# PSUM bank plan: a paired two-bank "B" tile for attention scores, three "A" banks, a new rotation for the projections, and program order on the neighborhood-attention score matmuls

A Trainium2 kernel in Tile, reviewed for correctness before it was run.

## The reference

~~~python
import math
import jax, jax.numpy as jnp
from jax import lax
import numpy as np
D_MODEL = 1024
BATCH = 1
SEQ = 256
DEPTH = 2
CTX_LEN = 256
GRID_W = 64
MLA_HEADS = 8
MLA_NOPE = 64
MLA_ROPE = 32
MLA_V = 64
MLA_QK = MLA_NOPE + MLA_ROPE
Q_LORA = 768
KV_LORA = 256
NA_HEADS = 8
NA_DIM = 64
NA_KH = 8
NA_KW = 16
D_FF = 4 * D_MODEL
N_BRANCH = 2
ROPE_BASE = 10000.0
ROPE_PAIRS = MLA_ROPE // 4
EPS = 1e-6
Q_BLOCK = 128
OFF_CQ = N_BRANCH * D_MODEL
OFF_CKV = OFF_CQ + Q_LORA
OFF_KR = OFF_CKV + KV_LORA
OFF_NA = OFF_KR + MLA_ROPE
IN_COLS = OFF_NA + 3 * NA_HEADS * NA_DIM
kernel_name = "hybrid_mla_natten_dit_trunk"
def rms_norm(x, g):
    xf = x.astype(jnp.float32)
    y = xf * lax.rsqrt(jnp.mean(xf * xf, axis=-1, keepdims=True) + EPS)
    return (y * g.astype(jnp.float32)).astype(x.dtype)
def modulate(h, shift, scale):
    return h * (1 + scale) + shift
def rope_half(x, ang):
    m = x.shape[-1] // 2
    x1, x2 = x[..., :m], x[..., m:]
    cos = jnp.cos(ang).astype(x.dtype)
    sin = jnp.sin(ang).astype(x.dtype)
    return jnp.concatenate([x1 * cos - x2 * sin, x1 * sin + x2 * cos], axis=-1)
def rope_2d(x, ang_r, ang_c):
    half = x.shape[-1] // 2
    return jnp.concatenate([rope_half(x[..., :half], ang_r), rope_half(x[..., half:], ang_c)], axis=-1)
def mixer_proj(h, w_in, g_qa, w_uq, g_kva, w_ukv, g_mq, g_mk, g_nq, g_nk):
    b_, s_ = h.shape[0], h.shape[1]
    p = h @ w_in
    gate_logits = p[..., :OFF_CQ]
    c_q = p[..., OFF_CQ:OFF_CKV]
    c_kv = p[..., OFF_CKV:OFF_KR]
    k_r = p[..., OFF_KR:OFF_NA]
    na = p[..., OFF_NA:].reshape(b_, s_, 3, NA_HEADS, NA_DIM)
    mq = (rms_norm(c_q, g_qa) @ w_uq).reshape(b_, s_, MLA_HEADS, MLA_QK)
    kv = (rms_norm(c_kv, g_kva) @ w_ukv).reshape(b_, s_, MLA_HEADS, MLA_NOPE + MLA_V)
    k_nope, mv = kv[..., :MLA_NOPE], kv[..., MLA_NOPE:]
    k_rope = jnp.broadcast_to(k_r[:, :, None, :], (b_, s_, MLA_HEADS, MLA_ROPE))
    mk = jnp.concatenate([k_nope, k_rope], axis=-1)
    mq = rms_norm(mq, g_mq)
    mk = rms_norm(mk, g_mk)
    nq = rms_norm(na[:, :, 0], g_nq)
    nk = rms_norm(na[:, :, 1], g_nk)
    nv = na[:, :, 2]
    return gate_logits, mq, mk, mv, nq, nk, nv
def dense_attention(q, k, v):
    scale = 1.0 / math.sqrt(q.shape[-1])
    s = jnp.einsum("bqhd,bkhd->bhqk", q, k).astype(jnp.float32) * scale
    p = jax.nn.softmax(s, axis=-1).astype(v.dtype)
    return jnp.einsum("bhqk,bkhe->bqhe", p, v)
def blocked_attention(q, k, v):
    b_, s_, h_, d_ = q.shape
    nb = s_ // Q_BLOCK
    qb = jnp.moveaxis(q.reshape(b_, nb, Q_BLOCK, h_, d_), 1, 0)
    ob = lax.map(lambda blk: dense_attention(blk, k, v), qb)
    return jnp.moveaxis(ob, 0, 1).reshape(b_, s_, h_, v.shape[-1])
def neighborhood_attention(q, k, v, k_ctx, v_ctx, rpb):
    b_, s_, h_, d_ = q.shape
    rows = s_ // GRID_W
    kh = min(NA_KH, rows)
    kw = NA_KW
    scale = 1.0 / math.sqrt(d_)
    to_grid = lambda t: t.reshape(b_, rows, GRID_W, h_, d_).transpose(1, 0, 3, 2, 4)
    q_g, k_g, v_g = to_grid(q), to_grid(k), to_grid(v)
    cols = jnp.arange(GRID_W)
    c_start = jnp.clip(cols - kw // 2, 0, GRID_W - kw)
    col_idx = c_start[:, None] + jnp.arange(kw)[None, :]
    dc_idx = col_idx - cols[:, None] + (NA_KW - 1)
    rpb_cols = rpb[:, :, dc_idx]
    def row_fn(args):
        q_r, r = args
        r_start = jnp.clip(r - kh // 2, 0, rows - kh)
        k_rows = lax.dynamic_slice_in_dim(k_g, r_start, kh, axis=0)
        v_rows = lax.dynamic_slice_in_dim(v_g, r_start, kh, axis=0)
        k_win = k_rows[:, :, :, col_idx]
        v_win = v_rows[:, :, :, col_idx]
        dr_idx = r_start + jnp.arange(kh) - r + (NA_KH - 1)
        bias = jnp.transpose(jnp.take(rpb_cols, dr_idx, axis=1), (0, 2, 1, 3))
        s_win = jnp.einsum("bhqd,ibhqjd->bhqij", q_r, k_win).astype(jnp.float32) * scale
        s_win = (s_win + bias.astype(jnp.float32)).reshape(b_, h_, GRID_W, kh * kw)
        s_ctx = jnp.einsum("bhqd,bkhd->bhqk", q_r, k_ctx).astype(jnp.float32) * scale
        p = jax.nn.softmax(jnp.concatenate([s_win, s_ctx], axis=-1), axis=-1).astype(v.dtype)
        p_win = p[..., :kh * kw].reshape(b_, h_, GRID_W, kh, kw)
        p_ctx = p[..., kh * kw:]
        return (jnp.einsum("bhqij,ibhqjd->bhqd", p_win, v_win)
                + jnp.einsum("bhqk,bkhd->bhqd", p_ctx, v_ctx))
    o = lax.map(row_fn, (q_g, jnp.arange(rows)))
    return o.transpose(1, 0, 3, 2, 4).reshape(b_, s_, h_ * d_)
def gated_merge(gate_logits, y_mla, y_na, w_mla_o, w_na_o, w_out):
    g = jax.nn.sigmoid(gate_logits.astype(jnp.float32)).astype(y_mla.dtype)
    y = g[..., :D_MODEL] * (y_mla @ w_mla_o) + g[..., D_MODEL:] * (y_na @ w_na_o)
    return y @ w_out
def squared_relu_mlp(h, w_ff1, w_ff2):
    return jnp.square(jax.nn.relu(h @ w_ff1)) @ w_ff2
def _normal(key, shape, scale):
    return jax.random.normal(key, shape, jnp.float32) * scale
def setup_inputs(seed: int = 0) -> dict:
    key = jax.random.key(seed)
    ks = jax.random.split(key, 24)
    L = DEPTH
    gain = lambda k, n: 1.0 + _normal(k, (L, n), 0.1)
    return {
        "x": _normal(ks[0], (BATCH, SEQ, D_MODEL), 1.0),
        "c": _normal(ks[1], (BATCH, D_MODEL), 1.0),
        "ctx": _normal(ks[2], (BATCH, CTX_LEN, D_MODEL), 1.0),
        "c_ctx": _normal(ks[3], (D_MODEL,), 1.0),
        "w_ada": _normal(ks[4], (L, D_MODEL, 6 * D_MODEL), D_MODEL ** -0.5),
        "b_ada": _normal(ks[5], (L, 6 * D_MODEL), 0.02),
        "g_attn": gain(ks[6], D_MODEL),
        "w_in": _normal(ks[7], (L, D_MODEL, IN_COLS), D_MODEL ** -0.5),
        "g_qa": gain(ks[8], Q_LORA),
        "w_uq": _normal(ks[9], (L, Q_LORA, MLA_HEADS * MLA_QK), Q_LORA ** -0.5),
        "g_kva": gain(ks[10], KV_LORA),
        "w_ukv": _normal(ks[11], (L, KV_LORA, MLA_HEADS * (MLA_NOPE + MLA_V)), KV_LORA ** -0.5),
        "g_mla_q": gain(ks[12], MLA_QK),
        "g_mla_k": gain(ks[13], MLA_QK),
        "g_na_q": gain(ks[14], NA_DIM),
        "g_na_k": gain(ks[15], NA_DIM),
        "rpb": _normal(ks[16], (L, NA_HEADS, 2 * NA_KH - 1, 2 * NA_KW - 1), 0.1),
        "w_mla_o": _normal(ks[17], (L, MLA_HEADS * MLA_V, D_MODEL), (MLA_HEADS * MLA_V) ** -0.5),
        "w_na_o": _normal(ks[18], (L, NA_HEADS * NA_DIM, D_MODEL), (NA_HEADS * NA_DIM) ** -0.5),
        "w_out": _normal(ks[19], (L, D_MODEL, D_MODEL), D_MODEL ** -0.5),
        "g_mlp": gain(ks[20], D_MODEL),
        "w_ff1": _normal(ks[21], (L, D_MODEL, D_FF), D_MODEL ** -0.5),
        "w_ff2": _normal(ks[22], (L, D_FF, D_MODEL), D_FF ** -0.5),
    }
def reference(x, c, ctx, c_ctx, w_ada, b_ada, g_attn, w_in, g_qa, w_uq, g_kva, w_ukv,
              g_mla_q, g_mla_k, g_na_q, g_na_k, rpb, w_mla_o, w_na_o, w_out,
              g_mlp, w_ff1, w_ff2):
    b_, s_, _ = x.shape
    l_ = ctx.shape[1]
    t = jnp.arange(s_)
    inv_freq = ROPE_BASE ** (-jnp.arange(ROPE_PAIRS, dtype=jnp.float32) / ROPE_PAIRS)
    ang_r = ((t // GRID_W).astype(jnp.float32)[:, None] * inv_freq)[:, None, :]
    ang_c = ((t % GRID_W).astype(jnp.float32)[:, None] * inv_freq)[:, None, :]
    silu_c = jax.nn.silu(c)
    silu_ctx = jax.nn.silu(c_ctx)
    x_lat, x_ctx = x, ctx
    for l in range(DEPTH):
        last = l == DEPTH - 1
        mod_lat = (silu_c @ w_ada[l] + b_ada[l])[:, None, :]
        mod_ctx = silu_ctx @ w_ada[l] + b_ada[l]
        sh1, sc1, gt1, sh2, sc2, gt2 = jnp.split(mod_lat, 6, axis=-1)
        csh1, csc1, cgt1, csh2, csc2, cgt2 = jnp.split(mod_ctx, 6, axis=-1)
        proj_w = (w_in[l], g_qa[l], w_uq[l], g_kva[l], w_ukv[l],
                  g_mla_q[l], g_mla_k[l], g_na_q[l], g_na_k[l])
        h_c = modulate(rms_norm(x_ctx, g_attn[l]), csh1, csc1)
        gl_c, mq_c, mk_c, mv_c, nq_c, nk_c, nv_c = mixer_proj(h_c, *proj_w)
        h = modulate(rms_norm(x_lat, g_attn[l]), sh1, sc1)
        gl, mq, mk, mv, nq, nk, nv = mixer_proj(h, *proj_w)
        mq = jnp.concatenate([mq[..., :MLA_NOPE], rope_2d(mq[..., MLA_NOPE:], ang_r, ang_c)], axis=-1)
        mk = jnp.concatenate([mk[..., :MLA_NOPE], rope_2d(mk[..., MLA_NOPE:], ang_r, ang_c)], axis=-1)
        y_mla = blocked_attention(mq, jnp.concatenate([mk_c, mk], axis=1),
                                  jnp.concatenate([mv_c, mv], axis=1)).reshape(b_, s_, MLA_HEADS * MLA_V)
        y_na = neighborhood_attention(nq, nk, nv, nk_c, nv_c, rpb[l])
        x_lat = x_lat + gt1 * gated_merge(gl, y_mla, y_na, w_mla_o[l], w_na_o[l], w_out[l])
        if not last:
            y_mla_c = dense_attention(mq_c, mk_c, mv_c).reshape(b_, l_, MLA_HEADS * MLA_V)
            y_na_c = dense_attention(nq_c, nk_c, nv_c).reshape(b_, l_, NA_HEADS * NA_DIM)
            x_ctx = x_ctx + cgt1 * gated_merge(gl_c, y_mla_c, y_na_c, w_mla_o[l], w_na_o[l], w_out[l])
            h2_c = modulate(rms_norm(x_ctx, g_mlp[l]), csh2, csc2)
            x_ctx = x_ctx + cgt2 * squared_relu_mlp(h2_c, w_ff1[l], w_ff2[l])
        h2 = modulate(rms_norm(x_lat, g_mlp[l]), sh2, sc2)
        x_lat = x_lat + gt2 * squared_relu_mlp(h2, w_ff1[l], w_ff2[l])
    return x_lat
_drawn_inputs = setup_inputs
def setup_inputs(seed=0):
    import zlib
    import numpy as np
    out = dict(_drawn_inputs(seed))
    spreads = {}
    factors = {'g_attn': 3.37,
     'g_qa': 8.0,
     'g_kva': 3.461,
     'g_mla_q': 8.0,
     'g_mla_k': 8.0,
     'g_na_q': 8.0,
     'g_na_k': 8.0,
     'rpb': 8.0}
    for name, (base, spread) in spreads.items():
        noise = np.random.default_rng([zlib.crc32(name.encode()), seed]).standard_normal(out[name].shape)
        drawn = base * np.exp(spread * noise) if base else spread * noise
        out[name] = __import__('jax').numpy.asarray(drawn.astype(out[name].dtype))
    for name, factor in factors.items():
        out[name] = (out[name] * factor).astype(out[name].dtype)
    return out
~~~

## The kernel before

This version passed the check below.

Parts that the change does not touch are left out, as marked.

~~~python
from contextlib import ExitStack
import concourse.bass as bass
import concourse.tile as tile
from concourse import mybir
from concourse._compat import with_exitstack
F32 = mybir.dt.float32
F32R = mybir.dt.float32r
AF = mybir.ActivationFunctionType
ALU = mybir.AluOpType
AX = mybir.AxisListType.X
D = 1024
KD = 8
DEPTH = 2
LC = 256
LX = 256
TT = LC + LX
GW = 64
ROWS = LX // GW
NH = 8
NOPE = 64
RD = 32
HD = 64
QK = NOPE + RD
QL = 768
KVL = 256
DFF = 4096
OFF_CQ = 2 * D
OFF_CKV = OFF_CQ + QL
OFF_KR = OFF_CKV + KVL
OFF_NA = OFF_KR + RD
RW = 31
RPB = 15 * RW
EPS = 1e-6
NRAW, NHL, NTMP = 5, 3, 5
NG0 = 6
CQ = ((0,1,2),(3,4,5),())
NSP = (4, 4, 4)
QSC = float(QK) ** -0.5
NSC = float(HD) ** -0.5
@with_exitstack
def trunk(ctx: ExitStack, tc, t):
    nc = tc.nc
    PSUM = bass.MemoryType.PSUM
    const = ctx.enter_context(tc.tile_pool(name="const", bufs=1))
    wp = ctx.enter_context(tc.tile_pool(name="w", bufs=1))
    act = ctx.enter_context(tc.tile_pool(name="act", bufs=1))
    sp = ctx.enter_context(tc.tile_pool(name="sp", bufs=1))
    pp = ctx.enter_context(tc.tile_pool(name="pp", bufs=1, space=PSUM))
    BANKS = {"A": 2, "B": 3, "C": 2, "D": 1}
    def ps(tag):
        return pp.tile([128, 512], F32, tag="ps" + tag, name="ps" + tag, bufs=BANKS[tag])
    cyc = [0]
    def psx():
        cyc[0] += 1
        return ps("ABCBABC"[cyc[0] % 7])
    ident = const.tile([128, 128], F32, name="ident")
    nc.sync.dma_start(out=ident, in_=t["ident"])
    rev = const.tile([128, 128], F32, name="rev")
    wmask = const.tile([128, GW], F32, name="wmask")
    ropec = const.tile([128, 2, 2, RD], F32, name="ropec")
    ropeq = const.tile([128, DEPTH, 2, 2, RD], F32, name="ropeq")
    gqr = const.tile([128, DEPTH, RD], F32, name="gqr")
    gkr = const.tile([128, DEPTH, RD], F32, name="gkr")
    gcm = const.tile([QK, DEPTH], F32, name="gcm")
    gcn = const.tile([128, DEPTH], F32, name="gcn")
    def bc(ap2d):
        return bass.AP(tensor=ap2d.tensor, offset=ap2d.offset, ap=[[0, 128]] + list(ap2d.ap))
    ones = const.tile([128, 4], F32, name="ones")
    nc.vector.memset(ones[:, 0:1], 1.0 / D)
    nc.vector.memset(ones[:, 1:2], 1.0 / QL)
    nc.vector.memset(ones[:, 2:3], 1.0 / KVL)
    nc.vector.memset(ones[:, 3:4], 1.0)
    mhalf = const.tile([128, 1], F32, name="mhalf")
    nc.vector.memset(mhalf, -0.5)
    NPR = 48 + 8 + 8 + 6 + 2
    prow = [const.tile([NPR, 128], F32, name=f"prow{l}") for l in range(DEPTH)]
    crow = const.tile([16, 128], F32, name="crow")
    pT = const.tile([128, DEPTH, NPR], F32, name="pT")
    cT = const.tile([128, 16], F32, name="cT")
    xT_d = tc.dram_tile([128, KD, TT], F32, name="xT_d")
    g_d = tc.dram_tile([128, 16, TT], F32, name="g_d")
    def mm3(out, sh, sl, mh, ml, first, last):
        nc.tensor.matmul(out, sh, mh, start=first, stop=False)
        nc.tensor.matmul(out, sh, ml, start=False, stop=False)
        nc.tensor.matmul(out, sl, mh, start=False, stop=last)
    def raw_tile():
        return wp.tile([128, 1024], F32, tag="raw", name="raw", bufs=NRAW)
    def hl_tile():
        hi = wp.tile([128, 1024], F32R, tag="whi", name="whi", bufs=NHL)
        lo = wp.tile([128, 1024], F32R, tag="wlo", name="wlo", bufs=NHL)
# ... lines 91 to 93 left out
    def wraw(w, k0, kc, c0, cols, alt=None):
        raw = v3(alt() if alt else raw_tile(), kc, cols)
        nc.sync.dma_start(
            out=raw,
# ... lines 98 to 106 left out
    def proj_a(w, k0, kc, f0, nf, moves, cols, evac, bank=None):
        mh, ml = moves
        N = cols.stop - cols.start
        per = 8 // kc
        for f in range(0, nf, per):
            raw = wraw(w, k0, kc, (f0 + f) * 128, per * 128)
            h, lo = wsplit(raw, kc, per * 128)
            for j in range(per):
                fs = slice(j * 128, (j + 1) * 128)
                o = (ps(bank[(f + j) % len(bank)]) if bank else psx())[:, :N]
                for k in range(kc):
                    mm3(o, h[:, k, fs], lo[:, k, fs], mh(k)[:, cols], ml(k)[:, cols], k == 0, k == kc - 1)
# ... lines 119 to 122 left out
    def step(n=1):
        while n and side:
            if next(side[0], side) is side:
                side.pop(0)
            else:
                n -= 1
    def rsqrt(dst, src):
# ... lines 130 to 134 left out
    silu = const.tile([128, KD, 32], F32, name="silu")
    modT = [const.tile([128, 48, 2], F32, name=f"modT{l}") for l in range(DEPTH)]
    A1 = [const.tile([128, KD, 2], F32, name=f"A1_{l}") for l in range(DEPTH)]
    A2 = [const.tile([128, KD, 2], F32, name=f"A2_{l}") for l in range(DEPTH)]
    G1 = [const.tile([128, KD, 2], F32, name=f"G1_{l}") for l in range(DEPTH)]
    def mod_use(l, j, f, n, m):
        if j in (1, 4):
            go = 48 if j == 1 else 56
            A = (A1 if j == 1 else A2)[l]
            nc.vector.scalar_tensor_tensor(
# ... lines 145 to 149 left out
    def ada_unit(l, j, f, bank="C", alt=None, defer=False, n=2):
        c0 = j * 8 + f
        o = ps(bank)
        for r in range(2):
            raw = wraw(t["w_ada"][l], r * 4, 4, c0 * 128, n * 128, alt)
            for g in range(4):
                k = r * 4 + g
                nc.tensor.matmul(
                    o[32 * g:32 * g + 32, :n * 128], silu[:, k], raw[:, g],
                    start=(r == 0), stop=(r == 1),
                    tile_position=(0, 32 * g),
                )
        s = sp.tile([128, 256], F32, tag="ada", name="ada", bufs=2)
        nc.scalar.activation(out=s[:, :n * 128], in_=o[:, :n * 128], func=AF.Copy)
        def second():
            o2 = ps(bank)
            for b in range(n):
                nc.tensor.transpose(o2[:, b * 128:(b + 1) * 128], s[:, b * 128:(b + 1) * 128], ident)
            m = modT[l][:, c0:c0 + n, :]
            nc.vector.tensor_reduce(
# ... lines 170 to 174 left out
            mod_use(l, j, f, n, m)
        if not defer:
            return second()
        ada_late.append(second)
    ada_late = []
    def ada_side(parts, acc):
        for l, j in parts:
            a = acc()
            for k in range(KD):
                raw = wraw(t["w_ada"][l], k, 1, j * D, D)[:, 0]
                for z in range(2):
                    sc = silu[:, k, z:z + 1]
                    if k == 0:
                        nc.vector.tensor_scalar(out=a[:, z], in0=raw, scalar1=sc, scalar2=None, op0=ALU.mult)
                    else:
                        nc.vector.scalar_tensor_tensor(out=a[:, z], in0=raw, scalar=sc, in1=a[:, z],
                                                       op0=ALU.mult, op1=ALU.add)
                yield
            o = ps("C")
            for g in range(4):
                nc.tensor.matmul(o[32 * g:32 * g + 32, :], ones[:, 3:4].to_broadcast([128, 32]),
                                 a[:, g // 2, g % 2 * 512:g % 2 * 512 + 512], start=True, stop=True,
                                 tile_position=(0, 32 * g))
            s = sp.tile([128, TT], F32, tag="tmp", name="ada", bufs=NTMP)
            nc.scalar.activation(out=s, in_=o, func=AF.Copy)
            yield
            o = ps("C")
            for b in range(4):
                nc.tensor.transpose(o[:, b * 128:(b + 1) * 128], s[:, b * 128:(b + 1) * 128], ident)
            m = modT[l][:, j * 8:j * 8 + 8, :]
            o = o.rearrange("p (b z h i) -> p z h b i", b=4, z=2, h=2)[:, :, :, :, 0]
# ... lines 206 to 210 left out
    def r_tok(acc, T, col):
        nt = T // 128
        o = ps("D")
        for i in range(nt):
            nc.tensor.matmul(o[:, i:i + 1], acc[:, i * 128:(i + 1) * 128], ones[:, col:col + 1],
                             start=True, stop=True)
        ms = sp.tile([128, 4], F32, tag="ms", name="ms", bufs=2)
        nc.vector.tensor_scalar(out=ms[:, :nt], in0=o[:, :nt], scalar1=EPS, scalar2=None, op0=ALU.add)
        r = sp.tile([128, 4], F32, tag="rt", name="rt", bufs=4)
        rsqrt(r[:, :nt], ms[:, :nt])
        return r
    def r_bcast(r, T, bank="D"):
        o = ps(bank)
        for i in range(T // 128):
            nc.tensor.matmul(o[:, i * 128:(i + 1) * 128], r[:, i:i + 1].to_broadcast([128, 128]), ident,
                             start=True, stop=True)
        return o
    def sumsq(xT, T):
        acc = sp.tile([128, TT], F32, tag="acc", name="acc", bufs=2)
        for k in range(KD):
            sq = sp.tile([128, TT], F32, tag="tmp", name="sq", bufs=NTMP)
            if k == 0:
                nc.scalar.activation(out=acc[:, :T], in_=xT[:, k, :], func=AF.Square)
            else:
                nc.scalar.activation(out=sq[:, :T], in_=xT[:, k, :], func=AF.Square)
                nc.vector.tensor_tensor(out=acc[:, :T], in0=acc[:, :T], in1=sq[:, :T], op=ALU.add)
        return acc
    def norm_apply(k, xT, R, A, SH, hh, hl, streams):
        T = streams[-1][1].stop
        u = sp.tile([128, TT], F32, tag="tmp", name="u", bufs=NTMP)
# ... lines 241 to 248 left out
    def atile(tag, T=TT, dt=F32R, n=8):
        a = act.tile([128, 4096], dt, tag=tag, name=tag, bufs=2 if tag in "hG" else 1)
# ... lines 251 to 257 left out
    def rows_t(l):
        o = ps("D")
        nc.tensor.transpose(o[:, :NPR], prow[l], ident[:NPR, :NPR])
        nc.vector.tensor_copy(pT[:, l, :], o[:, :NPR])
    warm = const.tile([128, 1], F32, name="warm")
# ... lines 263 to 266 left out
    xpool = pre_ctx.enter_context(tc.tile_pool(name="pre", bufs=1))
    xT = xpool.tile([128, KD, TT], F32, name="xT")
    gcm2 = xpool.tile([NOPE, DEPTH], F32, name="gcm2")
    gcn2 = xpool.tile([128, DEPTH], F32, name="gcn2")
    xrow = act.tile([128, 4096], F32, tag="G", name="xrow", bufs=2).rearrange("p (i d) -> p i d", i=4)
    for i in range(4):
        src = t["ctx"] if i < 2 else t["x"]
        nc.sync.dma_start(out=xrow[:, i], in_=src[0, (i % 2) * 128:(i % 2 + 1) * 128, :])
    load_rows(0, nc.scalar)
    o = ps("D")
    nc.tensor.transpose(o[:, :16], crow, ident[:16, :16])
    nc.vector.tensor_copy(cT, o[:, :16])
    nc.vector.memset(silu, 0.0)
    e = const.tile([128, 16], F32, name="e")
# ... lines 281 to 283 left out
    for z in range(2):
        cs = slice(8 - 8 * z, 16 - 8 * z)
        nc.vector.tensor_tensor(out=silu[:, :, z], in0=cT[:, cs], in1=e[:, cs], op=ALU.mult)
    rows_t(0)
    def late_consts():
# ... lines 289 to 292 left out
        dma(out=gcm[0:NOPE, :], in_=t["g_mla_q"][:, 0:NOPE].rearrange("l d -> d l"))
        dma(out=gcm2, in_=t["g_mla_k"][:, 0:NOPE].rearrange("l d -> d l"))
        for z in (0, HD):
            dma(out=gcn[z:z + HD, :], in_=t["g_na_q"].rearrange("l d -> d l"))
            dma(out=gcn2[z:z + HD, :], in_=t["g_na_k"].rearrange("l d -> d l"))
        dma(out=rev, in_=t["rev"])
        dma(out=wmask, in_=t["wmask"])
        load_rows(1, nc.gpsimd)
        keep, v = tc.keep_in_program_order, nc.vector
        keep(v.memset(gcm[NOPE:QK, :], 1.0))
        keep(v.tensor_scalar(out=gqr, in0=gqr, scalar1=QSC, scalar2=None, op0=ALU.mult))
        keep(v.scalar_tensor_tensor(out=gcm[0:NOPE], in0=gcm[0:NOPE], scalar=QSC, in1=gcm2, op0=ALU.mult, op1=ALU.mult))
        keep(v.scalar_tensor_tensor(out=gcn, in0=gcn, scalar=NSC, in1=gcn2, op0=ALU.mult, op1=ALU.mult))
        for l in range(DEPTH):
            keep(v.tensor_tensor(out=ropeq[:, l].rearrange("p a b d -> p (a b) d"),
                                 in0=ropec.rearrange("p a b d -> p (a b) d"),
                                 in1=gqr[:, l, :].unsqueeze(1).to_broadcast([128, 4, RD]), op=ALU.mult))
    def load_xT(k):
        o = ps("ABBABBAB"[k])
        for i in range(4):
            nc.tensor.transpose(o[:, i * 128:(i + 1) * 128], xrow[:, i, k * 128:(k + 1) * 128], ident)
        if k % 2:
            nc.vector.tensor_copy(xT[:, k, :], o)
        else:
            nc.scalar.activation(out=xT[:, k, :], in_=o, func=AF.Copy)
    for k in range(KD):
        load_xT(k)
    ss0 = const.tile([128, 4], F32, name="ss0")
    for i in range(4):
        junk = xpool.tile([128, D], F32, tag="junk", name="junk", bufs=1)
        nc.scalar.activation(out=junk, in_=xrow[:, i], func=AF.Square, accum_out=ss0[:, i:i + 1])
    nc.vector.tensor_scalar(out=ss0, in0=ss0, scalar1=1.0 / D, scalar2=EPS, op0=ALU.mult, op1=ALU.add)
    r0 = sp.tile([128, 4], F32, tag="rt", name="rt", bufs=4)
    r0_ins = rsqrt(r0, ss0)
    R0p = r_bcast(r0, TT, "A")
    R0 = sp.tile([128, TT], F32, tag="acc", name="R0", bufs=2)
    nc.vector.tensor_copy(R0, R0p)
    spare = act.tile([128, 6144], F32, tag="M", name="spare", bufs=1).rearrange("p (i n) -> p i n", i=6)
    nalt = [0]
    def alt():
        nalt[0] += 1
        return spare[:, nalt[0] % 6]
    both = [(0, slice(0, LC)), (1, slice(LC, TT))]
    fill = []
    def filler(n, bank="C"):
        flush()
        for _ in range(min(n, len(fill))):
            ada_unit(*fill.pop(0), bank, None, True)
    def rms_x(xT, T, n):
        n = min(n, len(fill))
        left = list(range(6))
        if n:
            sp_ = act.tile([128, 6144], F32, tag="M", name="spare", bufs=1).rearrange("p (i n) -> p i n", i=6)
        done = [0]
        def unit():
            pend = list(ada_late)
            ada_late.clear()
            if done[0] < n:
                done[0] += 1
                ada_unit(*fill.pop(0), "C", lambda: sp_[:, left.pop(0)] if left else raw_tile(), True)
            for p in pend:
                p()
# ... lines 355 to 359 left out
        R = r_bcast(r, T)
# ... lines 361 to 363 left out
    def flush():
        while ada_late:
            ada_late.pop(0)()
    for l in range(DEPTH):
        last = l == DEPTH - 1
        c_lat = slice(LC, TT)
        c_all = slice(0, TT)
        c_q = c_lat if last else c_all
        TQ = c_q.stop - c_q.start
        q0 = c_q.start // 128
        nq = TQ // 128
        w_in = t["w_in"][l]
        SH1, SH2, GT2 = modT[l][:, 0:8, :], modT[l][:, 24:32, :], modT[l][:, 40:48, :]
        if l == 0:
            R = R0
        else:
            R = rms_x(xT, TT, NSP[2])
        hh, hl = atile("h"), atile("h")
        cqp = [ps(b) for b in "AABBBC"]
        groups = ((0, 1), (1, 1), (2, 2), (4, 2), (6, 2)) if l == 0 else ((0, 2), (2, 2), (4, 2), (6, 2))
        def ada2(gi):
            if l == 0 and gi < len(groups):
                k, n = groups[gi]
                ada_unit(0, 1, k, "C", alt, n=n)
                ada_unit(0, 0, k, "D", alt, n=n)
        ada2(0)
        for gi, (k0, n) in enumerate(groups):
            ks = range(k0, k0 + n)
            raws = [wraw(w_in, k, 1, OFF_CQ, QL) for k in ks]
            ada2(gi + 1)
            for k, raw in zip(ks, raws):
                norm_apply(k, xT, R, A1[l], SH1, hh, hl, both)
                wh, wl = wsplit(raw, 1, QL)
                for f in range(6):
                    fs = slice(f * 128, (f + 1) * 128)
                    mm3(cqp[f][:, :TQ], wh[:, 0, fs], wl[:, 0, fs], hh[:, k, c_q], hl[:, k, c_q],
                        k == 0, k == KD - 1)
        if l == 0:
# ... lines 402 to 408 left out
        ap = ap_ctx.enter_context(tc.tile_pool(name=f"attn{l}", bufs=1))
        ch, cl = atile("G"), atile("G")
        def lat_evac(f, g, src, cols, acc, first):
            n = cols.stop - cols.start
            sq = acc if first else sp.tile([128, TT], F32, tag="tmp", name="sq", bufs=NTMP)
            nc.scalar.activation(out=sq[:, :n], in_=src, func=AF.Square)
            if not first:
                nc.vector.tensor_tensor(out=acc[:, :n], in0=acc[:, :n], in1=sq[:, :n], op=ALU.add)
            nc.scalar.activation(out=ch[:, f, cols], in_=src, func=AF.Copy, scale=g)
            nc.vector.scalar_tensor_tensor(out=cl[:, f, cols], in0=src, scalar=g,
                                           in1=ch[:, f, cols].bitcast(F32), op0=ALU.mult, op1=ALU.subtract)
        acck = sp.tile([128, TT], F32, tag="acc", name="acck", bufs=2)
        def ckv_evac(f, o):
            lat_evac(6 + f, pT[:, l, 70 + f:71 + f], o, c_all, acck, f == 0)
        mqk = act.tile([128, 6144], F32, tag="M", name="mqk", bufs=1)
        mqk = mqk.rearrange("p (t h d) -> p t h d", t=8, h=NH)
        mq, mk = mqk[:, 0:4], mqk[:, 4:8]
        mv = ap.tile([128, 4, NH, HD], F32, tag="v", name="mv", bufs=1)
        kr = ap.tile([128, 4, RD], F32, tag="kr", name="kr", bufs=1)
        krs = ap.tile([128, 4], F32, tag="krs", name="krs", bufs=1)
        def proj_b(load, nk, act_h, act_l, toks, N, evac):
            tiles = [load(i) for i in range(nk)]
            total = sum(len(x[2]) for x in tiles)
            for p0 in range(0, len(toks), 2):
                pair = toks[p0:p0 + 2]
                outs = [ps("A")[:, :N] for _ in pair]
                n = 0
                for wh, wl, ks in tiles:
                    for j, k in enumerate(ks):
                        for o, tk in zip(outs, pair):
                            cs = slice(tk * 128, (tk + 1) * 128)
                            mm3(o, act_h(k)[:, cs], act_l(k)[:, cs], wh[:, j], wl[:, j], n == 0, n == total - 1)
                        n += 1
                for o, tk in zip(outs, pair):
                    evac(tk, o)
        H = lambda k: hh[:, k]
# ... lines 445 to 451 left out
        def small(tag, n=8, bufs=4):
            return sp.tile([128, n], F32, tag=tag, name=tag, bufs=bufs)
        def sqt():
            return sp.tile([128, TT], F32, tag="tmp", name="sq", bufs=NTMP)
# ... lines 456 to 462 left out
        def hstat(name):
            return ap.tile([128, 4, NH], F32, name=name)
        def rope(z, tab, lt, n):
            a = sp.tile([128, 256], F32, tag="ro", name="ro", bufs=2)[:, :n * RD].rearrange("p (h d) -> p h d", h=n)
            b = sp.tile([128, 256], F32, tag="ro", name="ro", bufs=2)[:, :n * RD].rearrange("p (h d) -> p h d", h=n)
            cs = tab[:, lt, 0, :].unsqueeze(1).to_broadcast([128, n, RD])
            sn = tab[:, lt, 1, :].unsqueeze(1).to_broadcast([128, n, RD])
            nc.gpsimd.tensor_tensor(out=a, in0=z, in1=cs, op=ALU.mult)
            nc.gpsimd.tensor_tensor(out=b, in0=z, in1=sn, op=ALU.mult)
            for half in range(2):
# ... lines 473 to 477 left out
        def kr_evac(_, o):
            z = sp.tile([128, TT], F32, tag="tmp", name="krT", bufs=NTMP)
            nc.scalar.activation(out=z[:RD, :], in_=o[:RD, :], func=AF.Copy)
            krT.append(z)
        krT = []
        def kr_tok():
            z = krT[0]
            o2 = ps("D")
            for tk in range(4):
                nc.tensor.transpose(o2[:, tk * RD:(tk + 1) * RD], z[:RD, tk * 128:(tk + 1) * 128], ident[:RD, :RD])
            o2 = o2[:, :4 * RD].rearrange("p (t d) -> p t d", t=4)
            sq = sqt()[:, :4 * RD].rearrange("p (t d) -> p t d", t=4)
# ... lines 490 to 495 left out
        accq = sp.tile([128, TT], F32, tag="acc", name="accq", bufs=2)
        def ckv_kr_evac(f, o):
            for q in CQ[f]:
                lat_evac(q, pT[:, l, 64 + q:65 + q], cqp[q][:, :TQ], c_q, accq, q == CQ[0][0])
            (ckv_evac if f < 2 else kr_evac)(f, o)
        proj_a(w_in, 0, KD, OFF_CKV // 128, 3, (H, Lo), c_all, ckv_kr_evac, "CDC")
        rq = r_tok(accq, TQ, 1)
        rk = r_tok(acck, TT, 2)
        def gate_evac(f, o):
            g = sp.tile([128, TT], F32, tag="tmp", name="g", bufs=NTMP)
# ... lines 506 to 566 left out
        def qk_tile():
            return ap.tile([128, 512], F32R, tag="qk", name="qk", bufs=8)
        def split_ps(hi, lo, src, g=None):
            if g is None:
                nc.scalar.activation(out=hi, in_=src, func=AF.Copy)
                nc.vector.tensor_tensor(out=lo, in0=src, in1=hi.bitcast(F32), op=ALU.subtract)
            else:
                nc.scalar.activation(out=hi, in_=src, func=AF.Copy, scale=g)
                nc.vector.scalar_tensor_tensor(out=lo, in0=src, scalar=g, in1=hi.bitcast(F32),
                                               op0=ALU.mult, op1=ALU.subtract)
        def prep_mla(h):
            o = ps("C")
            for tk in range(q0, 4):
                nc.tensor.transpose(o[:QK, tk * 128:(tk + 1) * 128], mq[:, tk, h, :], ident)
            qh, ql = qk_tile(), qk_tile()
            split_ps(qh[:QK, c_q], ql[:QK, c_q], o[:QK, c_q], gcm[:, l:l + 1])
            o = ps("C")
            for tk in range(4):
                nc.tensor.transpose(o[:QK, tk * 128:(tk + 1) * 128], mk[:, tk, h, :], ident)
            kh, kl = qk_tile(), qk_tile()
            split_ps(kh[:QK, :], kl[:QK, :], o[:QK, :])
            return qh, ql, kh, kl, h
        def score_mla(o, p, tk, K):
            qh, ql, kh, kl, _ = p
            cs = slice(tk * 128, (tk + 1) * 128)
            mm3(o, qh[:QK, cs], ql[:QK, cs], kh[:QK, :K], kl[:QK, :K], True, True)
        def prep_na(hp):
            cs = slice(2 * hp * HD, (2 * hp + 2) * HD)
            o = ps("C")
            for tk in range(q0, 4):
                nc.tensor.transpose(o[:, tk * 128:(tk + 1) * 128], nqk[:, tk, cs], rev if tk >= 2 else ident)
            qh, ql = qk_tile(), qk_tile()
            split_ps(qh[:, c_q], ql[:, c_q], o[:, c_q], gcn[:, l:l + 1])
            o = ps("C")
            for tk in range(4):
                nc.tensor.transpose(o[:, tk * 128:(tk + 1) * 128], nqk[:, 4 + tk, cs], ident)
            kh, kl = qk_tile(), qk_tile()
            split_ps(kh, kl, o)
            biases = []
            for h in (2 * hp, 2 * hp + 1):
                bias = ap.tile([128, 2, ROWS, GW], F32, tag="bias", name="bias", bufs=4)
                for row in range(ROWS):
                    src = bass.AP(tensor=t["rpb"].tensor, offset=(l * NH + h) * RPB + (7 - row) * RW + 15 - (GW - 1),
                                  ap=[[1, GW], [RW, ROWS], [1, GW]])
                    pr = (row % 2) * 64
                    nc.sync.dma_start(out=bias[pr:pr + 64, row // 2], in_=src)
                nc.gpsimd.tensor_tensor(out=bias.rearrange("p a i j -> p (a i) j"),
                                        in0=bias.rearrange("p a i j -> p (a i) j"),
                                        in1=wmask.unsqueeze(1).to_broadcast([128, 2 * ROWS, GW]), op=ALU.add)
                biases.append(bias)
            return qh, ql, kh, kl, biases
        def softmax(o, K, sc=None):
            nm = small("nm", 1)
            nc.vector.tensor_reduce(out=nm, in_=o, op=ALU.max, axis=AX, negate=True)
            pt = ap.tile([128, TT], F32, tag="P", name="P", bufs=4)
            s = small("sm", 1)
            if sc is not None:
                nm2 = small("nm2", 1)
                nc.vector.tensor_tensor(out=nm2, in0=nm, in1=sc, op=ALU.mult)
                nm = nm2
            nc.scalar.activation(out=pt[:, :K], in_=o, func=AF.Exp, bias=nm, scale=1.0 if sc is None else sc,
                                 accum_out=s)
            ri = small("ri", 1)
# ... lines 630 to 632 left out
        def flip(P, K, perm):
            out = []
            for kp in range(K // 256):
                o = ps("C")
                for kt in range(2):
                    for i, pt in enumerate(P):
                        nc.tensor.transpose(o[:, kt * 256 + i * 128:kt * 256 + (i + 1) * 128],
                                            pt[:, (kp * 2 + kt) * 128:(kp * 2 + kt + 1) * 128], perm if K == TT else ident)
                pT_ = ap.tile([128, 2, 256], F32, tag="PT", name="PT", bufs=4)
                if kp == 0:
                    nc.scalar.activation(out=pT_, in_=o.rearrange("p (a n) -> p a n", a=2), func=AF.Copy)
                else:
                    nc.vector.tensor_copy(pT_, o.rearrange("p (a n) -> p a n", a=2))
                out.append(pT_)
            return out
        groups = ([] if last else [([0, 1], LC, 0)]) + [([2, 3], TT, 1)]
        def mix(yo, st, K, vsel, hp, ta, tb):
            oc = slice(st * 256, (st + 1) * 256)
            nkt = K // 128
            for kt in range(nkt):
                def av(z, tr):
                    return nc.tensor.matmul(
                        yo[z * 64:(z + 1) * 64, oc], vsel(kt, 2 * hp + z), tr[kt // 2][:, kt % 2, :],
                        start=kt == 0, stop=kt == nkt - 1, tile_position=(0, z * 64))
                first = av(1, tb)
                with tc.issue_after(first.ins):
                    av(0, ta)
        def attend_mla(vsel, ev):
            nxt = prep_mla(0)
            for hp in range(NH // 2):
                pa = nxt
                pb = prep_mla(2 * hp + 1)
                yo = ps("D")
                def soft(p, toks, K):
                    P = []
                    for tk in toks:
                        o = ps("B")[:, :K]
                        score_mla(o, p, tk, K)
                        P.append(softmax(o, K, qrs[:, tk, p[4]:p[4] + 1]))
                    return flip(P, K, ident)
                for gi, (toks, K, st) in enumerate(groups):
                    ta = soft(pa, toks, K)
                    if gi == len(groups) - 1 and hp < NH // 2 - 1:
                        nxt = prep_mla(2 * hp + 2)
                    tb = soft(pb, toks, K)
                    mix(yo, st, K, vsel, hp, ta, tb)
                ev(hp, yo[:, c_q])
        def attend_na(vsel, ev):
            nxt = prep_na(0)
            for hp in range(NH // 2):
                qh, ql, kh, kl, biases = nxt
                yo = ps("D")
                def scores(os, tk, K):
                    cs = slice(tk * 128, (tk + 1) * 128)
                    for n, (q_, k_) in enumerate(((qh, kh), (qh, kl), (ql, kh))):
                        for z in range(2):
                            zs = slice(z * HD, (z + 1) * HD)
                            nc.tensor.matmul(os[z], q_[zs, cs], k_[zs, :K], start=n == 0, stop=n == 2)
                for gi, (toks, K, st) in enumerate(groups):
                    P = [[], []]
                    if K == LC:
                        banks = [ps("B") for _ in range(2)]
                        for i, tk in enumerate(toks):
                            os = [b[:, i * LC:(i + 1) * LC] for b in banks]
                            scores(os, tk, K)
                        for i, tk in enumerate(toks):
                            for z in range(2):
                                P[z].append(softmax(banks[z][:, i * LC:(i + 1) * LC], K))
                    else:
                        for tk in toks:
                            os = [ps("B") for _ in range(2)]
                            scores(os, tk, K)
                            for z in range(2):
                                b = biases[z][:, tk - 2].rearrange("p i j -> p (i j)")
                                nc.vector.tensor_tensor(out=os[z][:, LC:TT], in0=os[z][:, LC:TT], in1=b, op=ALU.add)
                                P[z].append(softmax(os[z], K))
                    if gi == len(groups) - 1 and hp < NH // 2 - 1:
                        nxt = prep_na(hp + 1)
                    ta, tb = (flip(p, K, rev) for p in P)
                    mix(yo, st, K, vsel, hp, ta, tb)
                ev(hp, yo[:, c_q])
        yv = act.tile([128, 4096], F32, tag="G", name="yv", bufs=2)
        y1 = yv[:, :2048].rearrange("p (k n) -> p k n", k=4)
        nv = yv[:, 2048:].rearrange("p (t n) -> p t n", t=4)
        def ev_y1(hp, o):
            nc.scalar.activation(out=y1[:, hp, c_q], in_=o, func=AF.Copy)
        attend_mla(lambda kt, h: mv[:, kt, h, :], ev_y1)
        nqk = act.tile([128, 4096], F32, tag="G", name="nqk", bufs=2).rearrange("p (t n) -> p t n", t=8)
        nrs = ap.tile([128, 8, NH], F32, name="nrs")
        def chunk_na(part, half, toks):
            def evac(tk, o):
                cs = slice(half * 256, (half + 1) * 256)
                if part == 2:
                    nc.scalar.activation(out=nv[:, tk, cs], in_=o, func=AF.Copy)
                    return
                i = 4 * part + tk
                nc.scalar.activation(out=nqk[:, i, cs], in_=o, func=AF.Copy)
                head_ss(nrs[:, i, half * 4:half * 4 + 4], nqk[:, i, cs].rearrange("p (h d) -> p h d", h=4), 4, HD)
                if half == 1:
                    fin_r(nrs[:, i, :], nrs[:, i, :], HD)
                    z = nqk[:, i, :].rearrange("p (h d) -> p h d", h=NH)
                    nc.gpsimd.tensor_tensor(out=z, in0=z, in1=nrs[:, i, :].unsqueeze(2).to_broadcast([128, NH, HD]),
                                            op=ALU.mult)
            proj_b(loader(w_in, 0, OFF_NA + part * 512 + half * 256, 256, 4, 8), 2, H, Lo, toks, 256, evac)
            if (part, half) in ((0, 1), (2, 0), (2, 1)):
                step(2)
        if l == 0:
            side.append(ada_side(((0, 2), (0, 4)), lambda: ap.tile([128, 2, D], F32, tag="v", name="ada", bufs=1)))
        for part in (1, 0, 2):
            for half in range(2):
                chunk_na(part, half, list(range(q0, 4)) if part == 0 else [0, 1, 2, 3])
        ym = act.tile([128, 6144], F32R, tag="M", name="ym", bufs=1).rearrange("p (z k n) -> p z k n", z=3, k=4)
        nc.scalar.activation(out=ym[:, 2, :, c_q], in_=y1[:, :, c_q], func=AF.Copy)
# ... lines 746 to 753 left out
        po = po_ctx.enter_context(tc.tile_pool(name=f"post{l}", bufs=1))
        xT = po.tile([128, KD, TQ], F32, name="xT")
        gh, gl = atile("h", TQ), atile("h", TQ)
        y1l = po.tile([128, 4096], F32R, tag="fl", name="y1l", bufs=1)[:, :2048].rearrange("p (k n) -> p k n", k=4)
# ... lines 758 to 762 left out
        if l == 0:
            acc1 = lambda: po.tile([128, 2, D], F32, tag="ada", name="ada", bufs=1)
            side.append(ada_side(((0, 3), (0, 5)), acc1))
        for f in range(0, 8, 2):
            if f == 4:
                nc.scalar.dma_start(out=xT, in_=xT_d[:, :, c_q])
            wab = [wsplit(wraw(w_, 0, 4, f * 128, 256), 4, 256) for w_ in (wa, wb)]
            for j in range(2):
                zs = [None, None]
                fs = slice(j * 128, (j + 1) * 128)
                g2 = po.tile([128, 2, TT], F32, tag="g2", name="g2", bufs=2)
                nc.scalar.dma_start(out=g2[:, :, :TQ], in_=g_d[:, f + j:f + j + 9:8, :TQ])
                for b in (0, 1):
                    (h, lo), (yh, yl) = wab[b], ys[b]
                    o = psx()[:, :TQ]
                    for k in range(4):
                        mm3(o, h[:, k, fs], lo[:, k, fs], yh(k), yl(k), k == 0, k == 3)
                    zs[b] = o
                for b in range(2):
                    nc.vector.scalar_tensor_tensor(out=g2[:, b, :TQ], in0=g2[:, b, :TQ], scalar=1.0, in1=zs[b],
                                                   op0=ALU.add, op1=ALU.mult)
                eng = nc.vector if f + j >= 6 else nc.gpsimd
                m = sp.tile([128, TT], F32, tag="tmp", name="m", bufs=NTMP)
                eng.tensor_tensor(out=m[:, :TQ], in0=g2[:, 0, :TQ], in1=g2[:, 1, :TQ], op=ALU.add)
# ... lines 787 to 789 left out
                step()
        streams = [(1, slice(0, LX))] if last else both
        loc = slice(0, TQ)
        def res_add(gate):
# ... lines 794 to 801 left out
        R = rms_x(xT, TQ, NSP[l])
# ... lines 803 to 805 left out
        def ff1(g):
            if g % 2 == 1:
                ah, al = atile("h", TQ), atile("h", TQ)
            else:
                ah = act.tile([128, 4096], F32R, tag="M", name="fa", bufs=1)[:, :8 * TQ].rearrange("p (k n) -> p k n", k=8)
                al = po.tile([128, 4096], F32R, tag="fl", name="fl", bufs=1)[:, :8 * TQ].rearrange("p (k n) -> p k n", k=8)
            def ev(f, o):
                r = sp.tile([128, TT], F32, tag="tmp", name="r", bufs=NTMP)
                nc.scalar.activation(out=r[:, :TQ], in_=o, func=AF.Relu)
                s = sp.tile([128, TT], F32, tag="tmp", name="s", bufs=NTMP)
# ... lines 816 to 820 left out
        if last:
            xo = [po.tile([128, D], F32, tag="xo", name="xo", bufs=2) for _ in range(2)]
        def emit_out(f):
            o = ps("C")
            for i in range(2):
                nc.tensor.transpose(o[:, i * 128:(i + 1) * 128], xT[:, f, i * 128:(i + 1) * 128], ident)
            for i in range(2):
                nc.vector.tensor_copy(xo[i][:, f * 128:(f + 1) * 128], o[:, i * 128:(i + 1) * 128])
                if f % 4 == 3:
                    cs = slice((f - 3) * 128, (f + 1) * 128)
                    (nc.sync, nc.scalar)[i].dma_start(out=t["out"][0, i * 128:(i + 1) * 128, cs], in_=xo[i][:, cs])
        def ff2(g, a):
            add = res_add(GT2)
# ... lines 834 to 852 left out
_INS = ["x", "c", "ctx", "c_ctx", "w_ada", "b_ada", "g_attn", "w_in", "g_qa", "w_uq", "g_kva", "w_ukv",
        "g_mla_q", "g_mla_k", "g_na_q", "g_na_k", "rpb", "w_mla_o", "w_na_o", "w_out", "g_mlp", "w_ff1", "w_ff2"]
def _consts():
# ... lines 856 to 862 left out
    C = np.concatenate([cr, cr, cc, cc], 1)
    S = np.concatenate([sr, -sr, sc, -sc], 1)
# ... lines 865 to 877 left out
def kernel(**inputs):
# ... lines 879 to 887 left out
    for name, a in src.items():
        arrays[f"in_{name}_dram"] = a
        t[name] = nc.dram_tensor(f"in_{name}_dram", a.shape, _mybir.dt.from_np(a.dtype), kind="ExternalInput").ap()
    t["out"] = nc.dram_tensor("out_0_dram", (1, LX, D), F32, kind="ExternalOutput").ap()
# ... lines 892 to 896 left out
~~~

## The change

The change regroups the eight PSUM banks. Tag "A" grows to three banks, and tag "B" becomes a single tile of two banks that attention takes whole through `psp()`. Other users take it one bank at a time through `ps("B")`. MLA attention issues the score matmuls of both query tiles before either softmax, and neighborhood attention puts its two heads in the two banks of one tile. `tc.keep_in_program_order` holds the interleaved head matmuls together so that the two row halves of the array are fed alternately.

~~~diff
--- before.py
+++ after.py
@@ -45,15 +45,24 @@
     wp = ctx.enter_context(tc.tile_pool(name="w", bufs=1))
     act = ctx.enter_context(tc.tile_pool(name="act", bufs=1))
     sp = ctx.enter_context(tc.tile_pool(name="sp", bufs=1))
     pp = ctx.enter_context(tc.tile_pool(name="pp", bufs=1, space=PSUM))
-    BANKS = {"A": 2, "B": 3, "C": 2, "D": 1}
+    BANKS = {"A": 3, "C": 2, "D": 1}
     def ps(tag):
+        if tag == "B":
+            if not halves:
+                t2 = psp()
+                halves.extend((t2[:, 0], t2[:, 1]))
+            return halves.pop(0)
         return pp.tile([128, 512], F32, tag="ps" + tag, name="ps" + tag, bufs=BANKS[tag])
+    halves = []
+    def psp():
+        halves.clear()
+        return pp.tile([128, 2, 512], F32, tag="psB", name="psB", bufs=1)
     cyc = [0]
     def psx():
         cyc[0] += 1
-        return ps("ABCBABC"[cyc[0] % 7])
+        return ps("ABACBAC"[cyc[0] % 7])
     ident = const.tile([128, 128], F32, name="ident")
     nc.sync.dma_start(out=ident, in_=t["ident"])
     rev = const.tile([128, 128], F32, name="rev")
     wmask = const.tile([128, GW], F32, name="wmask")
@@ -307,9 +316,9 @@
             keep(v.tensor_tensor(out=ropeq[:, l].rearrange("p a b d -> p (a b) d"),
                                  in0=ropec.rearrange("p a b d -> p (a b) d"),
                                  in1=gqr[:, l, :].unsqueeze(1).to_broadcast([128, 4, RD]), op=ALU.mult))
     def load_xT(k):
-        o = ps("ABBABBAB"[k])
+        o = ps("AAABBABA"[k])
         for i in range(4):
             nc.tensor.transpose(o[:, i * 128:(i + 1) * 128], xrow[:, i, k * 128:(k + 1) * 128], ident)
         if k % 2:
             nc.vector.tensor_copy(xT[:, k, :], o)
@@ -378,9 +387,10 @@
             R = R0
         else:
             R = rms_x(xT, TT, NSP[2])
         hh, hl = atile("h"), atile("h")
-        cqp = [ps(b) for b in "AABBBC"]
+        halves.clear()
+        cqp = [ps("A"), ps("A"), ps("A"), ps("B"), ps("B"), ps("C") if l else ps("C")]
         groups = ((0, 1), (1, 1), (2, 2), (4, 2), (6, 2)) if l == 0 else ((0, 2), (2, 2), (4, 2), (6, 2))
         def ada2(gi):
             if l == 0 and gi < len(groups):
                 k, n = groups[gi]
@@ -664,12 +674,13 @@
                 pb = prep_mla(2 * hp + 1)
                 yo = ps("D")
                 def soft(p, toks, K):
                     P = []
-                    for tk in toks:
-                        o = ps("B")[:, :K]
-                        score_mla(o, p, tk, K)
-                        P.append(softmax(o, K, qrs[:, tk, p[4]:p[4] + 1]))
+                    pb_ = psp()
+                    for i, tk in enumerate(toks):
+                        score_mla(pb_[:, i, :K], p, tk, K)
+                    for i, tk in enumerate(toks):
+                        P.append(softmax(pb_[:, i, :K], K, qrs[:, tk, p[4]:p[4] + 1]))
                     return flip(P, K, ident)
                 for gi, (toks, K, st) in enumerate(groups):
                     ta = soft(pa, toks, K)
                     if gi == len(groups) - 1 and hp < NH // 2 - 1:
@@ -686,22 +697,25 @@
                     cs = slice(tk * 128, (tk + 1) * 128)
                     for n, (q_, k_) in enumerate(((qh, kh), (qh, kl), (ql, kh))):
                         for z in range(2):
                             zs = slice(z * HD, (z + 1) * HD)
-                            nc.tensor.matmul(os[z], q_[zs, cs], k_[zs, :K], start=n == 0, stop=n == 2)
+                            mm = nc.tensor.matmul(os[z], q_[zs, cs], k_[zs, :K], start=n == 0, stop=n == 2)
+                            if n or z:
+                                tc.keep_in_program_order(mm)
                 for gi, (toks, K, st) in enumerate(groups):
                     P = [[], []]
                     if K == LC:
-                        banks = [ps("B") for _ in range(2)]
+                        banks = psp()
                         for i, tk in enumerate(toks):
-                            os = [b[:, i * LC:(i + 1) * LC] for b in banks]
+                            os = [banks[:, z, i * LC:(i + 1) * LC] for z in range(2)]
                             scores(os, tk, K)
                         for i, tk in enumerate(toks):
                             for z in range(2):
-                                P[z].append(softmax(banks[z][:, i * LC:(i + 1) * LC], K))
+                                P[z].append(softmax(banks[:, z, i * LC:(i + 1) * LC], K))
                     else:
                         for tk in toks:
-                            os = [ps("B") for _ in range(2)]
+                            os = psp()
+                            os = [os[:, z] for z in range(2)]
                             scores(os, tk, K)
                             for z in range(2):
                                 b = biases[z][:, tk - 2].rearrange("p i j -> p (i j)")
                                 nc.vector.tensor_tensor(out=os[z][:, LC:TT], in0=os[z][:, LC:TT], in1=b, op=ALU.add)
~~~

## The check

The check is the build for the chip, then a run in the instruction-level simulator with its race detector on. The run must end, and the outputs must be finite and agree with the reference within bounds. The ways it can end:

A. it passes
B. a data race: two accesses to the same memory (SBUF, PSUM or DRAM) that nothing orders, a PSUM bank conflict among them
C. a semaphore race: a wait that different increments can meet, or an increment or clear that is not ordered with a wait and can change what the wait sees
D. deadlock or hang: instructions wait on each other for ever, whether the build finds the cycle, the simulator stops, or the run times out
E. NaN or inf turns up in an output or on the way
F. wrong values: finite, but they differ from the reference by more than the check allows
G. a read of memory that was never written or still holds another tile's data, or an access out of bounds
H. the build refuses the kernel: no space, an operand or instruction that the hardware rules do not allow, or a check of the builder such as low-precision accumulation
I. the chip stops the program with an error

## The review, before the run

**PSUM space.** A takes 3 banks, C 2 and D 1. `pp.tile([128, 2, 512], F32, tag="psB", bufs=1)` is 4096 bytes per partition, which is 2 banks. The total is 8, as before. Every other tag is a whole number of banks, so `t2[:, 0]` and `t2[:, 1]` are each exactly one bank. No matmul output crosses a bank.

**Slot deadlock on the single "B" slot.** This is the main risk. A new pair gets the slot only when every access to the old pair is done. So at each first write of a new pair, no half of the old pair may have a later access in code order.
- `load_xT` uses "AAABBABA". k=3 and k=4 take the two halves, and both are copied out before k=6 opens a new pair. The unused half left by k=6 is dropped by `halves.clear()`.
- `cqp` holds its banks over the whole contraction. Without the clear, `cqp[3]` could be the second half of an old pair and `cqp[4]` the first half of a new one, which would be a cycle. The clear makes both halves come from one pair. The loop then holds A 3/3, B 2/2 and C 1/2. `ada_unit` cycles through the other C bank and D, as before.
- `ckv_kr_evac` drains cqp 0–2 at f=0 and 3–5 at f=1, while `proj_a` runs on "CDC". No A or B bank is requested before the drain.
- `psx` repeats B A C B A C A. B requests are 3 or 4 calls apart. The merge keeps two results live (`zs`), so its pairs are (B,A), (C,B), (A,C), (A,B), (A,C), (B,A), (C,A). None holds an old half while opening a new pair.
- `soft` opens one pair, writes both scores and finishes both softmaxes before the next `psp()`. The K==LC branch of `attend_na` does the same, and the other branch opens one pair per token tile. `psp()` clears `halves`, so no stale half can be handed out later.

**Other tags.** `proj_b` holds two A tiles of three. `prep_*`, `flip` and the ada work still cycle through two C banks, and `yo` keeps D. The 8 `qk` slots and 4 `P` slots see the same demand as before.

**Accumulation bits.** Per the Trainium skill's "PSUM — Partial Sum Buffer" page, a start clears the bits of the whole bank for the quadrants written. In `scores`, heads z=0 and z=1 interleave their groups but sit in different banks. With K==LC, token i=1 starts in the same bank as i=0 after that group's `stop`, and same-bank accesses within a tile stay ordered. The earlier version had this column layout too. The MLA scores of the two tokens are in different banks.

**Collisions.** ACT may read bank 0 while DVE or PE uses bank 1, which is legal. The two row halves (partitions 0–63 and 64–127) write different banks.

**Program order.** `keep_in_program_order(mm)` is applied to all but the first matmul of a block. It only adds edges along code order, and code order has a valid slot assignment, so it can close no cycle. The call already takes builder results in `late_consts`.

**Views and Python.** `ps("B")` now returns a view rather than a tile. Its visible uses slice it or pass it as a 2-D operand, and integer indexing followed by slicing is already used (`hh[:, k]` then `[:, cs]`). `os = [os[:, z] for z in range(2)]` reads the tile before rebinding the name. `ps` refers to `halves` and `psp` before their definitions, but no call happens that early. `ps("C") if l else ps("C")` is redundant and harmless.

**Uninitialised reads.** Every column that softmax reads is written by `scores` or `score_mla`: K columns per token. An unused half is never read.

**Numerics.** Operands and accumulation order per output are unchanged.

**Least trust.** The two-halves hand-out in `ps("B")` with `bufs=1` deserves the least. A user in the unshown code that keeps one half live across two more B requests would deadlock, though the visible evacuation style gives no sign of one.

Chances: A 0.86, B 0.02, C 0.01, D 0.06, E 0.005, F 0.015, G 0.01, H 0.015, I 0.005.

Forecast: A.

## The result

The version passed the check.

## An earlier try

An earlier version of this change deadlocked:

~~~text
DeadlockException: Deadlock detected!
Tile psB_210 (needed by I-307, InstMatmult from kernel.py::89) is waiting for a slot of tag 'psB' (without tag= or offset=, a tile's tag is its name) of pool 'pp' (bufs=1); all of that tag's slots are held by psB_173.
Tile whi_458 (needed by I-460, InstActivation from kernel.py::110) is waiting for a slot of tag 'whi' (without tag= or offset=, a tile's tag is its name) of pool 'w' (bufs=3); all of that tag's slots are held by whi_291, whi_359, whi_429.
Tile raw_676 (needed by I-677, InstDMACopy from kernel.py::102) is waiting for a slot of tag 'raw' (without tag= or offset=, a tile's tag is its name) of pool 'w' (bufs=5); all of that tag's slots are held by raw_383, raw_480, raw_482, raw_579, raw_581.
If the tiles on a line above must be live at the same time, raise bufs= for their tag or give some of them another tag.
  line 902, in kernel: with _tile.TileContext(nc) as tc:
~~~

From that version to this one:

~~~diff
--- before.py
+++ after.py
@@ -43,23 +43,26 @@
     PSUM = bass.MemoryType.PSUM
     const = ctx.enter_context(tc.tile_pool(name="const", bufs=1))
     wp = ctx.enter_context(tc.tile_pool(name="w", bufs=1))
     act = ctx.enter_context(tc.tile_pool(name="act", bufs=1))
     sp = ctx.enter_context(tc.tile_pool(name="sp", bufs=1))
     pp = ctx.enter_context(tc.tile_pool(name="pp", bufs=1, space=PSUM))
     BANKS = {"A": 3, "C": 2, "D": 1}
     def ps(tag):
         if tag == "B":
-            halves.append(psp() if len(halves) % 2 == 0 else halves[-1])
-            return halves[-1][:, (len(halves) - 1) % 2]
+            if not halves:
+                t2 = psp()
+                halves.extend((t2[:, 0], t2[:, 1]))
+            return halves.pop(0)
         return pp.tile([128, 512], F32, tag="ps" + tag, name="ps" + tag, bufs=BANKS[tag])
     halves = []
     def psp():
+        halves.clear()
         return pp.tile([128, 2, 512], F32, tag="psB", name="psB", bufs=1)
     cyc = [0]
     def psx():
         cyc[0] += 1
         return ps("ABACBAC"[cyc[0] % 7])
     ident = const.tile([128, 128], F32, name="ident")
     nc.sync.dma_start(out=ident, in_=t["ident"])
     rev = const.tile([128, 128], F32, name="rev")
     wmask = const.tile([128, GW], F32, name="wmask")
@@ -379,18 +382,19 @@
         q0 = c_q.start // 128
         nq = TQ // 128
         w_in = t["w_in"][l]
         SH1, SH2, GT2 = modT[l][:, 0:8, :], modT[l][:, 24:32, :], modT[l][:, 40:48, :]
         if l == 0:
             R = R0
         else:
             R = rms_x(xT, TT, NSP[2])
         hh, hl = atile("h"), atile("h")
+        halves.clear()
         cqp = [ps("A"), ps("A"), ps("A"), ps("B"), ps("B"), ps("C") if l else ps("C")]
         groups = ((0, 1), (1, 1), (2, 2), (4, 2), (6, 2)) if l == 0 else ((0, 2), (2, 2), (4, 2), (6, 2))
         def ada2(gi):
             if l == 0 and gi < len(groups):
                 k, n = groups[gi]
                 ada_unit(0, 1, k, "C", alt, n=n)
                 ada_unit(0, 0, k, "D", alt, n=n)
         ada2(0)
         for gi, (k0, n) in enumerate(groups):
~~~

## Which parts matter

Each of these was run through the same check:

- the change without its part at lines 55 to 55 (from `return ps("ABCBABC"[cyc[0] % 7])`) of the kernel before: passed the check
- the change without its part at lines 690 to 690 (from `nc.tensor.matmul(os[z], q_[zs, cs], k_[zs, :K], start=n == 0, stop=n =`) of the kernel before: passed the check

## Why

**What the earlier try decides.** That version counted B requests by parity and never reset the count: `halves.append(psp() if len(halves) % 2 == 0 else halves[-1])`. The string "AAABBABA" in `load_xT` makes three B requests, at k=3, 4 and 6. The first two share one pair, and k=6 opens a second pair with one half unused.

No other B request is shown before the `cqp` list. There `cqp[3]` took the unused half of the old pair and `cqp[4]` opened a new one.

In code order the old pair comes first. It is written by `load_xT` at k=6, and again by `cqp[3]` in every k trip, with its last read in `ckv_kr_evac`. The waiter is the first `mm3` matmul into `cqp[4]`, at k=0, f=4. The tool line fits: "Tile psB_210 (needed by I-307, InstMatmult from kernel.py::89)", held by psB_173. Line 89 of that version is the first matmul of `mm3`.

The waiter needs the whole old pair released, but seven more trips and the evacuation of `cqp[3]` still lie ahead of it. Those trips cannot all proceed. The blocked `cqp[4]` matmuls still have to read the split weights of k=0, 1 and 2, which fill the three `whi` slots. The split for k=3 then finds none, which is the second line of the message. The `raw` line is the same backlog further upstream.

**What repairs it.** `halves.clear()` before `cqp` drops the half left by k=6. The first B request then calls `psp()`, and at the next one `halves.pop(0)` hands the second half to `cqp[4]`. Both accumulators now live in one tile, whose release waits for their own matmuls and evacuations. No B request is shown between: `ada2` runs on C and D, and `proj_a` there on "CDC".

By reading, the `pop` form without this clear would hand out the same leftover half and deadlock the same way. That was not run.

**The clear inside `psp()`.** Attention takes whole pairs directly. If a half from before survived in `halves`, a later `ps("B")` would return a view of a tile that a newer pair in the single slot has already replaced in code order. The newer pair would then wait on an access that comes after it. `psp()` empties the list first, so this cannot arise. No run isolates this line.

**Attention.** `soft` writes `pb_[:, i, :K]` for both token tiles and finishes both softmaxes before anything else opens a pair. `attend_na` opens one pair per token tile, or one per group when K == LC, and reads it to the end before the next. The transposes in `flip` read the SBUF tile P, so no old pair is needed after its softmaxes. The cost is serialisation, not a cycle.

**Rotation and program order.** The run with the old string "ABCBABC" passed, so the new `psx` string is not needed for correctness. Neither string has two B's next to each other, and the merge keeps only two results in `zs`, so no live pair of results needs two B halves.

The run without `tc.keep_in_program_order(mm)` also passed. The two heads write separate banks, so the ordering only fixes the issue pattern.

**Space.** A 3, B 2, C 2 and D 1 make eight banks.

**Not settled.** The runs do not separate the two clears from the change to `pop`, and nothing shown says whether the new plan is faster.

## On a chip

The Trainium skill's "PSUM — Partial Sum Buffer" page says that two row tiles writing the same bank and quadrant at the same time raise a collision; the code gives each head its own bank through `os[z]`, so the score matmuls meet that rule by layout. Whether alternating the heads with `keep_in_program_order` gains any time in this kernel on a chip was not measured.

## The review in hindsight

The forecast was right. The step that decided it was "Without the clear, `cqp[3]` could be the second half of an old pair and `cqp[4]` the first half of a new one, which would be a cycle." That is the cycle that the earlier try reported. The review reached it by counting B requests through `load_xT` and noticing that k=6 leaves a half over.

It also applied a strict form of the rule: at the first write of a new pair, no half of the old pair should have a later access in code order. A later access that can run first need not block; here the full `whi` slots kept the later trips of `cqp[3]` from running first. It applied that rule to `load_xT`, `cqp`, `psx` and both attention loops. The order of its list of merge pairs assumes that the merge makes the first `psx` call, which the shown lines do not fix. The conclusion does not depend on that, since no two B's are adjacent at any offset.

The judgement that `keep_in_program_order` closes no cycle agrees with the pass. The run without it shows that it was not needed for correctness either.

## What to carry to other kernels

When several short-lived users share one multi-bank tile by halves, the slot is released only after the last access to either half, so count requests from the start of the program and see which users end up in the same tile. With one slot, a long-lived accumulator in a leftover half and its partner in a new tile can deadlock, here because the accumulator's later trips needed weight slots that the partner's blocked matmuls held; drop leftovers before such a group is handed out. In this message the first waiting tile pointed to the blocked accumulator, and the full `whi` slots below it closed the cycle; full staging slots further down can be its backlog.
